# A change to a kernel

A Trainium2 kernel in raw Bass. Each change is traced through the code before it is run; then its result is given, and at the end why.

## The inputs

From the reference program:

~~~python
D_MODEL = 1024
BATCH = 1
SEQ = 512
DEPTH = 1
N_META = 16
BLOCK = 128
MLA_HEADS = 8
QK_NOPE = 64
QK_ROPE = 32
V_HEAD = 64
Q_LORA = 256
KV_LORA = 128
ROPE_THETA = 10000.0
MLA_WIDTH = MLA_HEADS * V_HEAD
CONV_CH = 512
CONV_K = 31
CONV_WIDTH = CONV_CH
MIX_WIDTH = MLA_WIDTH + CONV_WIDTH
IN_COLS = 2 * CONV_CH + Q_LORA + KV_LORA + QK_ROPE
N_KEYS = 128
N_EXPERTS = N_KEYS * N_KEYS
PEER_HEADS = 8
PEER_DK = 128
PEER_DK_HALF = PEER_DK // 2
PEER_TOPK = 16
PEER_CHUNK = 128
NORM_EPS = 1e-6
DEPTH_2 = 2
N_A_LAYERS = DEPTH_2 // 2
N_B_LAYERS = DEPTH_2 - N_A_LAYERS
CONV_WIDTH_2 = 3
FFN_HIDDEN = -(-8 * D_MODEL // (3 * 256)) * 256
N_HEADS = 16
N_KV_GROUPS = 4
HEADS_PER_GROUP = N_HEADS // N_KV_GROUPS
HEAD_DIM = 64
L_CMP = 32
D_CMP = 16
L_SLC = 64
N_SEL = 16
WINDOW = 512
CMP_HIDDEN = 256
Q_BLOCK = 64
N_KV_SETS = 6
RMS_EPS = 1e-5
NEG_INF = -1e30
FORCE_BONUS = 1e4
_drawn_inputs = setup_inputs
def setup_inputs(seed=0):
    out = dict(first_inputs(seed))
    for name, value in second_inputs(seed + 1).items():
        if name != "x":
            out[name + "_2"] = value
    return out
def setup_inputs(seed=0):
    import zlib
    import numpy as np
    out = dict(_drawn_inputs(seed))
    spreads = {}
    factors = {'g_q': 3.397,
     'b_conv_ln': 3.054,
     'g_out_attn': 3.25,
     'g_out_conv': 3.24,
     'g_ffn_norm': 7.147,
     'kv_norm_2': 8.0,
     'cmp_pe_k_2': 22.827,
     'cmp_pe_v_2': 60.604,
     'b_norm_2': 8.0,
     'f_norm_2': 3.506}
    for name, (base, spread) in spreads.items():
        noise = np.random.default_rng([zlib.crc32(name.encode()), seed]).standard_normal(out[name].shape)
        drawn = base * np.exp(spread * noise) if base else spread * noise
        out[name] = __import__('jax').numpy.asarray(drawn.astype(out[name].dtype))
    for name, factor in factors.items():
        out[name] = (out[name] * factor).astype(out[name].dtype)
    return out
~~~

## The kernel

This version passes the check below. Parts that the changes do not touch are left out, as marked.

~~~python
from contextlib import ExitStack
import numpy as np
import concourse.bass as bass
from concourse import mybir
F32 = mybir.dt.float32
F32R = mybir.dt.float32r
F16 = mybir.dt.float16
U32 = mybir.dt.uint32
ALU = mybir.AluOpType
ACT = mybir.ActivationFunctionType
AX = mybir.AxisListType.X
P = 128
D = 1024
DT = D // P
SEQ = 512
NMETA = 16
# ... lines 17 to 19 left out
ST = SEQ // P
# ... lines 21 to 28 left out
CT = CC // P
CK = 31
NK = 128
PH = 8
# ... lines 33 to 37 left out
FT = F // P
NH = 16
NG = 4
HPG = NH // NG
HD = 64
LC = 32
DC = 16
NC = (SEQ - LC) // DC + 1
CH = 256
EPS2 = 1e-5
# ... lines 48 to 61 left out
class Lined:
    def __init__(self, nc, ctx, prefix=""):
        self.nc, self.ctx, self.prefix, self.n = nc, ctx, prefix, 0
    def __call__(self, name, shape, dt=F32):
        made = self.ctx.enter_context(self.nc.sbuf_tensor(self.prefix + name, shape, dt))
        over = -(-self.nc.sbuf_base // 32) * 32 % LINE
        if over:
            self.n += 1
            self.ctx.enter_context(self.nc.sbuf_tensor(f"{self.prefix}fill{self.n}_{name}", [P, (LINE - over) // 4], F32))
# ... lines 71 to 73 left out
        self.eng, self.sem, self.n = eng, sem, 0
    def step(self, ins):
        self.n += 1
        return ins.then_inc(self.sem, 1)
    def wait(self):
        self.eng.wait_ge(self.sem, self.n)
    def link(self, ins):
        self.step(ins)
        self.wait()
# ... lines 83 to 85 left out
        sb = Lined(nc, ctx)
# ... lines 87 to 90 left out
        self.ones = sb("ones", [P, P])
# ... lines 92 to 97 left out
    def part(self, name):
        return Part(self.feed, name)
    def gain(self, name, j):
        c = GCOL[name] + j
        return self.gains[:, c:c + 1]
    def real(self, j):
        return self.hT[:, j, NMETA:T1]
# ... lines 105 to 122 left out
class Stage:
    def __init__(self, kit, name):
        self.kit, self.nc, self.name = kit, kit.nc, name
# ... lines 126 to 135 left out
    def sb(self, name, shape, dt=F32):
        return Lined(self.nc, self.ctx, f"{self.name}_")(name, shape, dt)
    def banks(self, n=8):
        return self.ctx.enter_context(self.nc.psum_tensor(f"{self.name}_psum", [P, n, 512], F32))
    def sem(self, name):
        self.sems.append(self.nc.alloc_semaphore(f"{self.name}_{name}"))
        return self.sems[-1]
# ... lines 143 to 147 left out
        self.hi = sb("w_hi", [P, self.SLOTS, D], F32R)
        self.lo = sb("w_lo", [P, self.SLOTS, D], F32R)
        self.into = [ctx.enter_context(nc.semaphore(f"w_in{i}")) for i in range(self.SLOTS)]
        self.rounded = ctx.enter_context(nc.semaphore("w_rounded"))
        self.split = ctx.enter_context(nc.semaphore("w_split"))
        self.done = ctx.enter_context(nc.semaphore("w_done"))
        self.tiles, self.first, self.count = [], {}, {}
        for name, tiles in parts:
# ... lines 156 to 166 left out
    def round_to(self, act, m):
        for n in range(self.n_rounded, min(m, len(self.tiles))):
            c, x = self.tiles[n].shape[1], n % self.SLOTS
            act.wait_ge(self.into[x], 16 * (n // self.SLOTS + 1))
            if n >= self.SLOTS:
                act.wait_ge(self.done, n - self.SLOTS + 1)
            act.activation(self.hi[:, x, 0:c], self.buf[:, x, 0:c], ACT.Copy).then_inc(self.rounded, 1)
        self.n_rounded = max(self.n_rounded, min(m, len(self.tiles)))
    def split_to(self, eng, m):
        for n in range(self.n_split, min(m, len(self.tiles))):
            c, x = self.tiles[n].shape[1], n % self.SLOTS
            if self.splitter is not eng and n:
                eng.wait_ge(self.split, n)
            self.splitter = eng
            eng.wait_ge(self.rounded, n + 1)
            eng.tensor_tensor(self.lo[:, x, 0:c], self.buf[:, x, 0:c], self.hi[:, x, 0:c].bitcast(F32),
                              ALU.subtract).then_inc(self.split, 1)
        self.n_split = max(self.n_split, min(m, len(self.tiles)))
# ... lines 185 to 192 left out
    def round_to(self, act, m):
        self.feed.round_to(act, self.first + m)
    def split_to(self, eng, m):
        self.feed.split_to(eng, self.first + m)
# ... lines 197 to 204 left out
def tile(key, rhs=None, ks=DT, need=None, start=True, stop=True, by=None):
    start = start and by is None
    return dict(by=by, key=key, rhs=rhs, ks=range(ks) if isinstance(ks, int) else ks, need=need, start=start, stop=stop)
class SplitLinear:
    def __init__(self, st, slots, tiles, part, name="lin"):
        self.slots, self.tiles, self.ring = slots, tiles, part
        assert part.count >= len(tiles)
        self.index, self.place = {}, []
        s = -1
        for n, x in enumerate(tiles):
            s += x["start"]
            self.place.append(s)
            if x["stop"]:
                self.index[x["key"]] = n
        self.done = part.feed.done
        self.free = [st.sem(f"{name}_free{i}") for i in range(len(slots))]
        self.uses = s + 1
    def run(self, pe, only=None):
        for n, x in enumerate(self.tiles):
            if only is not None and not only(n):
                continue
            whi, wlo = self.ring.take(pe, n)
            if x["by"] is not None:
                x["by"](pe, whi, wlo).then_inc(self.done, 1)
                continue
            use = self.place[n]
            s = use % len(self.slots)
            if x["start"] and use >= len(self.slots):
                pe.wait_ge(self.free[s], use // len(self.slots))
            for i, k in enumerate(x["ks"]):
                if x["need"] is not None:
                    pe.wait_ge(x["need"][0], x["need"][1](k))
                c = slice(i * P, (i + 1) * P)
                for half, pair in enumerate(x["rhs"](k)):
                    mm = product(pe, self.slots[s][:, half, 0:pair[0].shape[-1]], (whi[:, c], wlo[:, c]), pair,
                                 x["start"] and i == 0, x["stop"] and i == len(x["ks"]) - 1)
            mm.then_inc(self.done, 1)
    def all_free(self, pe):
        for s in range(len(self.slots)):
            pe.wait_ge(self.free[s], len([u for u in range(self.uses) if u % len(self.slots) == s]))
    def arrived(self, eng, key):
        n = self.index[key]
        self.ring.done_by(eng, n + 1)
        s = self.place[n] % len(self.slots)
        return self.slots[s], self.free[s]
def rounding(lin, act, key):
    n = lin.index[key]
    lin.ring.round_to(act, min(n + 2, lin.ring.count))
    there = lin.arrived(act, key)
    lin.ring.round_to(act, min(n + 3, lin.ring.count))
    return there
class Split:
    def __init__(self, hi, lo):
        self.hi, self.lo = hi, lo
# ... lines 259 to 273 left out
    def __init__(self, st, name, src, dst, n, width, eps, gain, ps, parts, need=None, bufs=None, split=None):
        self.kit = st.kit
        self.src, self.dst, self.n, self.eps, self.gain = src, dst, n, eps, gain
        self.ps, self.parts, self.need, self.dim, self.split = ps, parts, need, n * P, split
        self.width = width
        sq, rs, tmp = bufs or (st.sb(f"{name}_sq", [P, 2, width]), st.sb(f"{name}_rs", [P, width]), None)
# ... lines 280 to 282 left out
        self.sq, self.rs = sq[:, :, 0:width], rs[:, 0:width]
# ... lines 284 to 294 left out
    def on_act(self, act, meanwhile=None):
        self.squares(act)
        if meanwhile is not None:
            meanwhile()
        self.take_root(act)
# ... lines 300 to 310 left out
    def on_pe(self, pe):
        for j in range(self.n):
            pe.wait_ge(self.squared, j + 1)
            for i, x in enumerate(self.cols(self.sq[:, j % 2, :])):
                mm = pe.matmul(self.ps[:, i, 0:x.shape[-1]], self.kit.ones[:, :], x,
                               start=(j == 0), stop=(j == self.n - 1))
            mm.then_inc(self.summed, 1)
    def on_dve(self, dve, own):
        self.variance(dve)
        self.finish(dve, own)
# ... lines 321 to 329 left out
    def scale(self, dve, own, src, gain, split, out):
        if split is None:
            for j in range(self.n):
                dve.scalar_tensor_tensor(out=self.dst(j), in0=src(j), scalar=gain(j), in1=self.rs,
                                         op0=ALU.mult, op1=ALU.mult).then_inc(out, 1)
            dve.wait_ge(out, self.n)
            return
        to, at = split
        for j in range(self.n + 2):
            if j < self.n:
                own.step(dve.scalar_tensor_tensor(out=self.tmp[:, j % 3, :], in0=src(j), scalar=gain(j),
                                                  in1=self.rs, op0=ALU.mult, op1=ALU.mult))
            if 0 <= j - 1 < self.n:
                own.step(to.write_hi(dve, at(j - 1), self.tmp[:, (j - 1) % 3, :]))
            if j >= 2:
                own.step(to.write_lo(dve, at(j - 2), self.tmp[:, (j - 2) % 3, :]))
            own.wait()
            if j >= 2:
                dve.nop().then_inc(out, 1)
class Late:
    def __init__(self, st, name, src, n, eps, gain, ps, need=None, square_gain=None, like=None, bufs=None):
        self.kit, self.src, self.n, self.eps, self.gain = st.kit, src, n, eps, gain
        self.ps, self.need, self.square_gain = ps, need, square_gain
# ... lines 353 to 365 left out
        self.split = st.sem(f"{name}_split")
        self.after = like
    def on_act(self, act, j0, j1):
        for j in range(j0, j1):
            if self.need is not None:
                act.wait_ge(self.need[0], self.need[1](j))
            if j >= 2:
                act.wait_ge(self.added, max(j - 1, 2))
            elif self.after is not None:
                act.wait_ge(self.after.added, self.n - 1 + j)
            if self.square_gain is None:
                act.activation(self.sq[:, j % 2, :], self.src(j), ACT.Square).then_inc(self.squared, 1)
            else:
                act.activation(self.sq[:, j % 2, :], self.src(j), ACT.Square, scale=self.square_gain(j)).then_inc(self.squared, 1)
    def root_on_act(self, act):
        act.wait_ge(self.var, 1)
        act.activation(self.rs[:, :], self.rs[:, :], ACT.Sqrt).then_inc(self.root, 1)
    def on_pool(self, pool, j0, j1):
        for j in range(j0, j1):
            pool.wait_ge(self.squared, j + 1)
            if j == 1:
                pool.tensor_tensor(self.total[:, :], self.sq[:, 0, :], self.sq[:, 1, :], ALU.add).then_inc(self.added, 2)
            elif j > 1:
                pool.wait_ge(self.added, j)
                pool.tensor_tensor(self.total[:, :], self.total[:, :], self.sq[:, j % 2, :], ALU.add).then_inc(self.added, 1)
    def on_pe(self, pe):
        pe.wait_ge(self.added, self.n)
        pe.matmul(self.ps, self.kit.ones[:, :], self.total[:, :], start=True, stop=True).then_inc(self.summed, 1)
    def high_on_act(self, act, to, j0=0, j1=None):
        for j in range(j0, self.n if j1 is None else j1):
            if self.need is not None:
                act.wait_ge(self.need[0], self.need[1](j))
            act.activation(to.hi[:, j, :], self.src(j), ACT.Copy, scale=self.gain(j)).then_inc(self.high, 1)
    def low_on_dve(self, dve, to, j0=0, j1=None):
        for j in range(j0, self.n if j1 is None else j1):
            dve.wait_ge(self.high, j + 1)
            dve.scalar_tensor_tensor(out=to.lo[:, j, :], in0=self.src(j), scalar=self.gain(j),
                                     in1=to.hi[:, j, :].bitcast(F32), op0=ALU.mult, op1=ALU.subtract)\
               .then_inc(self.split, 1)
    def root_on_dve(self, dve):
        dve.wait_ge(self.summed, 1)
        dve.tensor_scalar(self.rs[:, :], self.ps, 1.0 / (self.n * P), self.eps, ALU.mult, ALU.add).then_inc(self.var, 1)
        dve.wait_ge(self.root, 1)
        dve.reciprocal(self.rs[:, :], self.rs[:, :]).then_inc(self.made, 1)
        dve.wait_ge(self.made, 1)
def one_bank_slots(ps, first, n):
    return [ps[:, first + i:first + i + 1, :] for i in range(n)]
# ... lines 413 to 416 left out
class Conv:
    def __init__(self, kit, src, acc):
        self.kit, self.src, self.acc = kit, src, acc
# ... lines 420 to 423 left out
    def run(self, dve, own, m, there=CT):
        for _ in range(m):
            left = [c for c in range(there) if self.taps[c] < CK]
            if not left:
                return
            c = left[sum(self.taps) % len(left)]
            k = self.taps[c]
            src, acc = self.src[:, c, NMETA + k:NMETA + k + SEQ], self.acc[:, c, :]
            w = self.kit.gain("conv_w", k * CT + c)
            if self.last[c]:
                dve.wait_ge(own.sem, self.last[c])
            if k:
                ins = dve.scalar_tensor_tensor(out=acc, in0=src, scalar=w, in1=acc, op0=ALU.mult, op1=ALU.add)
            else:
                ins = dve.tensor_scalar(acc, src, w, self.kit.gain("conv_b", c), ALU.mult, ALU.add)
            own.step(ins)
            self.taps[c], self.last[c] = k + 1, own.n
def front(kit, out):
    nc, t = kit.nc, kit.t
    with Stage(kit, "front") as st:
        ps = st.banks()
        hn = out["hn"]
# ... lines 446 to 455 left out
        side = st.sem("side_loaded")
# ... lines 457 to 464 left out
        kn = Norm(st, "kn", lambda j: ckv[:, :], lambda j: ckv[:, :], 1, T1, EPS1,
# ... lines 466 to 468 left out
        tiles = []
# ... lines 470 to 478 left out
        lin = SplitLinear(st, two_bank_slots(ps, 0, 3), tiles, kit.part("front"))
# ... lines 480 to 488 left out
        with nc.Block() as block:
# ... lines 490 to 503 left out
            def _(pe):
# ... lines 505 to 524 left out
                for j in range(ST + 1):
                    if j >= 2:
                        pe.wait_ge(kv_free, HEADS // 2 + j - 1)
                    lo, m = (NMETA + j * P, P) if j < ST else (0, NMETA)
# ... lines 529 to 617 left out
                        own.step(dve.tensor_tensor(out["qT"][NOPE:DQ, 4 * c + a, :], rot[a * ROPE:(a + 1) * ROPE, 0, 0:SEQ],
                                                   rot[a * ROPE:(a + 1) * ROPE, 1, 0:SEQ], ALU.add))
# ... lines 620 to 622 left out
class Attention:
    def __init__(self, st, items, s_slots, pt_slots, o_slots, pcols, flush, lag=2, negated=False):
        self.items, self.st = items, st
# ... lines 626 to 641 left out
    def on_pe(self, pe, between=None):
# ... lines 643 to 677 left out
    def on_act(self, act, between=None):
# ... lines 679 to 711 left out
    def on_dve(self, dve, between=None):
        it, s, n_items = self.items, self.s, len(self.items)
        own = Count(dve, s["steps"])
# ... lines 715 to 734 left out
                    dve.tensor_reduce(self.nm[:, cn], S[:, x["lo"]:x["hi"]], AX, ALU.min).then_inc(s["maxed"], 1)
                else:
                    own.link(dve.tensor_reduce(self.mx[:, cn], S[:, x["lo"]:x["hi"]], AX, ALU.max))
                    dve.tensor_scalar(self.nm[:, cn], self.mx[:, cn], -x["scale"], None, ALU.mult)\
# ... lines 739 to 746 left out
                    dve.tensor_scalar(pr, pr, self.rl[:, c], y["gate"], ALU.mult, ALU.mult).then_inc(s["scaled"], 1)
# ... lines 748 to 753 left out
def mla(kit, io):
    nc = kit.nc
    with Stage(kit, "mla") as st:
        ps = st.banks()
# ... lines 758 to 761 left out
        for hp in range(HEADS // 2):
            for j in range(ST):
                for h in (2 * hp, 2 * hp + 1):
                    keys = (j + 1) * P
                    items.append(dict(
                        q=io["qT"][:, h, j * P:(j + 1) * P],
                        ks=[(io["kT"][:, h, 0:NMETA], off), (io["kT"][:, h, NMETA:NMETA + keys], 512)],
                        lo=off, hi=512 + keys, mask=(512 + j * P, kit.tri[:, :]),
# ... lines 770 to 789 left out
        with nc.Block() as block:
# ... lines 791 to 807 left out
            def _(act):
                def silu():
                    for c in range(CT):
                        act.wait_ge(ln.out, c + 1)
                        act.activation(acc[:, c, :], acc[:, c, :], ACT.Silu, bias=kit.gain("b_conv_ln", c),
                                       scale=kit.gain("g_conv_ln", c)).then_inc(silu_done, 1)
# ... lines 814 to 850 left out
def peer(kit, io):
# ... lines 852 to 854 left out
    with Stage(kit, "peer") as st:
        ps = st.banks()
        xn, idx, gate = io["xn"], io["idx"], io["gate"]
# ... lines 858 to 862 left out
        qT = at("qT", 4096, [P, PH, SEQ])
# ... lines 864 to 880 left out
        raw = Split(at("raw_hi", 20480, [P, DT, SEQ], F32R), at("raw_lo", 36864, [P, DT, SEQ], F32R))
# ... lines 882 to 905 left out
        total = nc.alloc_sbuf_tensor_at("peer_fn_total", [P, SEQ], F32, offset=io["mixT_at"] + 12288)
# ... lines 907 to 924 left out
        gcopied = st.sem("gates_copied")
# ... lines 926 to 944 left out
        fn = Late(st, "fn", kit.real, DT, EPS1, lambda j: kit.gain("g_ffn_norm", j), ps[:, 4, :],
                  need=(hsum, lambda j: j + 1), bufs=(Ao[:, 0:2, :], Ao[:, 2, :], total))
        tiles = [tile(("o", n), lambda k: [mix.pair(slice(None), k)], need=(mix_split, lambda k: k + 1)) for n in range(DT)]
        tiles += [tile(("q", n), lambda k: [raw.pair(slice(None), k)], need=(fn.split, lambda k: k + 1))
                  for n in range(DT)]
        lin = SplitLinear(st, one_bank_slots(ps, 0, 4), tiles, kit.part("peer"))
# ... lines 951 to 969 left out
        with nc.Block() as block:
# ... lines 971 to 1043 left out
            def _(pe):
# ... lines 1045 to 1049 left out
                def score(j, half):
                    pe.wait_ge(s_copied, 4 * j + 2 * half)
                    for h in range(PH):
                        lo = half * (P // 2)
# ... lines 1054 to 1168 left out
            def _(dve):
# ... lines 1170 to 1332 left out
                def second_of(s):
# ... lines 1334 to 1338 left out
                    else:
                        ins = dve.scalar_tensor_tensor(out=acc[:, :], in0=G[:, u % ROWS, :], scalar=share[:, s:s + 1],
# ... lines 1341 to 1384 left out
def short(kit):
    nc, t = kit.nc, kit.t
    with Stage(kit, "short") as st:
        ps = st.banks()
        hn = Split(st.sb("hn_hi", [P, DT, SEQ], F32R), st.sb("hn_lo", [P, DT, SEQ], F32R))
# ... lines 1390 to 1394 left out
        vc = st.sb("vc", [P, 2, SEQ])
# ... lines 1396 to 1402 left out
        tiles = []
# ... lines 1404 to 1408 left out
        lin = SplitLinear(st, one_bank_slots(ps, 0, 6), tiles, kit.part("short"))
        gained = st.sem("gains_made")
        with nc.Block() as block:
# ... lines 1412 to 1433 left out
            def _(act):
# ... lines 1435 to 1446 left out
                for i in range(DT):
# ... lines 1448 to 1450 left out
                    act.activation(cbuf[:, i % 2, :], slot[:, 0, :], ACT.Copy).then_inc(copied, 1)
                    act.wait_ge(copied, i + 1)
                    act.nop().then_inc(free, 1)
                lin.ring.round_to(act, len(tiles) + 2)
            @block.vector
            def _(dve):
# ... lines 1457 to 1467 left out
                dve.tensor_scalar(an.rs[:, :], an.rs[:, :], EPS2, None, ALU.add).then_inc(an.var, 1)
# ... lines 1469 to 1473 left out
                for i in range(DT):
# ... lines 1475 to 1477 left out
                    dve.nop().then_inc(free, 1)
                    own.link(dve.tensor_tensor(cv[:, i % 2, 2:], vc[:, i % 2, :], scale2[:, :], ALU.mult))
                    dve.scalar_tensor_tensor(out=kit.real(i), in0=kit.real(i), scalar=kit.gain("g_final", i),
                                             in1=gf.rs[:, :], op0=ALU.mult, op1=ALU.mult).then_inc(normed, 1)
# ... lines 1482 to 1488 left out
                    dve.nop().then_inc(free, 1)
# ... lines 1490 to 1492 left out
                for n in range(DT):
# ... lines 1494 to 1496 left out
                    dve.tensor_tensor(kit.real(n), kit.real(n), slot[:, 0, :], ALU.add).then_inc(added, 1)
                    dve.wait_ge(added, n + 1)
                    dve.nop().then_inc(free, 1)
def ffn(kit, layer, final=None):
    nc, t = kit.nc, kit.t
    with Stage(kit, f"ffn{layer}") as st:
        ps = st.banks()
        hn = Split(st.sb("hn_hi", [P, DT, SEQ], F32R), st.sb("hn_lo", [P, DT, SEQ], F32R))
# ... lines 1505 to 1518 left out
        tiles = []
# ... lines 1520 to 1522 left out
        for n in range(DT):
            for a, b in DOWN:
                tiles.append(tile(("d", n), lambda k: [mid.pair(slice(None), k)], ks=range(a, b),
                                  need=(mixed, lambda k: k + 1), start=(a == 0), stop=(b == FT)))
        lin = SplitLinear(st, one_bank_slots(ps, 0, 7), tiles, kit.part(f"ffn{layer}"))
        with nc.Block() as block:
            @block.sync
            def _(sp):
                lin.ring.load_to(sp, len(tiles) + 3)
                if last is not None:
                    for j in range(DT):
                        sp.wait_ge(last.out, j + 1)
                        sp.dma_start(final[j * P:(j + 1) * P, :], kit.real(j)).then_inc(stored, 16)
# ... lines 1536 to 1550 left out
            def _(act):
# ... lines 1552 to 1556 left out
                for i in range(FT):
# ... lines 1558 to 1563 left out
                    act.activation(silu[:, i % 2, :], gates[:, i % 2, :], ACT.Silu).then_inc(silued, 1)
                lin.ring.round_to(act, len(tiles) + 2)
                if last is not None:
                    last.on_act(act)
            @block.vector
            def _(dve):
                own = Count(dve, own_sem)
                fn.low_on_dve(dve, hn)
                fn.root_on_dve(dve)
                for i in range(FT):
                    slot, free = lin.arrived(dve, ("g", i))
                    if i >= 2:
                        dve.wait_ge(silued, i - 1)
                    dve.tensor_tensor(gates[:, i % 2, :], slot[:, 0, :], fn.rs[:, :], ALU.mult).then_inc(g_scaled, 1)
                    dve.wait_ge(g_scaled, i + 1)
                    dve.nop().then_inc(free, 1)
                    slot, free = lin.arrived(dve, ("u", i))
                    if i >= 2:
                        dve.wait_ge(multiplied, i - 1)
                    dve.tensor_tensor(ups[:, i % 2, :], slot[:, 0, :], fn.rs[:, :], ALU.mult).then_inc(u_scaled, 1)
                    dve.wait_ge(u_scaled, i + 1)
                    dve.nop().then_inc(free, 1)
                    dve.wait_ge(silued, i + 1)
                    if i >= 2:
                        dve.wait_ge(mixed, i - 1)
                    dve.tensor_tensor(prod[:, i % 2, :], ups[:, i % 2, :], silu[:, i % 2, :], ALU.mult)\
                       .then_inc(multiplied, 1)
                    dve.wait_ge(multiplied, i + 1)
                    own.link(mid.write_hi(dve, (slice(None), i), prod[:, i % 2, :]))
                    mid.write_lo(dve, (slice(None), i), prod[:, i % 2, :]).then_inc(mixed, 1)
                for n in range(DT):
                    slot, free = lin.arrived(dve, ("d", n))
                    dve.tensor_tensor(kit.real(n), kit.real(n), slot[:, 0, :], ALU.add).then_inc(added, 1)
                    dve.wait_ge(added, n + 1)
                    dve.nop().then_inc(free, 1)
                if last is not None:
                    last.on_dve(dve, own)
def nsa_in(kit, io):
    nc, t = kit.nc, kit.t
# ... lines 1603 to 1610 stand in the diff
        w2 = st.sb("w2", [P, 2, 2, HD])
        pe2 = st.sb("pe2", [P, 2, LC])
        hid = st.sb("hid", [P, 2, NG * NC])
        hid4 = st.sb("hid4", [P, 2, NG, HPG * KC])
# ... lines 1615 to 1621 stand in the diff
        def values(i):
# ... lines 1623 to 1628 stand in the diff
                        x = hn.pair(slice(None), k, slice(j * P, (j + 1) * P))
                        mm = product(pe, ps[:, 4 + j, :], x, (whi[:, c], wlo[:, c]), k == 0, k == DT - 1)
# ... lines 1631 to 1637 stand in the diff
                    mm = product(pe, ps[:, 4, j * 3 * NH:(j + 1) * 3 * NH],
                                 hn.pair(slice(None), k, slice(j * P, (j + 1) * P)), (whi[:, c], wlo[:, c]),
# ... lines 1640 to 1656 stand in the diff
                    sp.dma_start(io["qT"][HD:HD + 2, h, :], t["c_qrows"][2 * h:2 * h + 2, :]).then_inc(side, 16)
                for g in range(NG):
                    for b in range(2):
                        sp.dma_start(io["kT"][HD:HD + 2, b, g, :], t["c_krows"]).then_inc(side, 16)
# ... lines 1661 to 1760 stand in the diff
                                X[:, kind, win, g, :, :], raw[:, g, :].rearrange("p (n r) -> p n r", r=DC)[:, :, 0:DC:2],
                                pe2[:, kind, win * DC:(win + 1) * DC:2].unsqueeze(1)
# ... lines 1763 to 1770 stand in the diff
         [(1, 1, 1), (1, 2, 1), (1, 3, 1), (1, 3, 3)])
SUMS = ([(0, 0, 0, 0)], [(0, 1, 1, 0), (0, 3, 3, 384)], [(0, 2, 2, 0), (1, 2, 2, 256)], [(1, 0, 0, 0)],
        [(1, 1, 1, 0), (1, 3, 3, 384)])
NK5 = len(SEGMENTS)
KC = 32
def nsa(kit, io):
    nc, t = kit.nc, kit.t
    with Stage(kit, "nsa") as st:
        ps = st.banks()
        q, k, v = io["qT"], io["kT"], io["v"]
        R = HD + 2
        q2 = Split(nc.alloc_sbuf_tensor_at("nsa_q_hi", [R, NH, SEQ], F32R, offset=kit.feed.at),
                   nc.alloc_sbuf_tensor_at("nsa_q_lo", [R, NH, SEQ], F32R, offset=io["qT_at"]))
        k2 = Split(st.sb("k_hi", [R, 2, NG, SEQ], F32R),
                   nc.alloc_sbuf_tensor_at("nsa_k_lo", [R, 2, NG, SEQ], F32R, offset=io["kT_at"]))
        v2 = Split(st.sb("v_hi", [P, ST, 2 * NG * HD], F32R),
                   nc.alloc_sbuf_tensor_at("nsa_v_lo", [P, ST, 2 * NG * HD], F32R, offset=io["v_at"]))
        kc2 = Split(st.sb("kc_hi", [R, NG, KC], F32R), st.sb("kc_lo", [R, NG, KC], F32R))
        vc2 = Split(nc.alloc_sbuf_tensor_at("nsa_vc_hi", [P, HPG, NG * HD], F32R, offset=kit.feed.at + NH * SEQ * 4),
                    st.sb("vc_lo", [P, HPG, NG * HD], F32R))
        ident, tri = st.sb("ident", [P, P], F32R), st.sb("tri", [P, P], F32R)
        vis = st.sb("vis", [P, ST, HPG * KC], F32R)
        mask4 = st.sb("mask4", [P, HPG])
        PR = 2 * NK5
        probs = st.sb("probs", [P, PR, SEQ])
        probs_c = st.sb("probs_c", [P, SEQ])
        XS = 4
# ... lines 1798 to 1800 left out
        least_c, sums_c, over_c = (st.sb(n, [P, ST * HPG]) for n in ("least_c", "sums_c", "over_c"))
# ... lines 1802 to 1820 left out
        ones = [0 if h is None else 1 for g, h, i in units]
# ... lines 1822 to 1842 left out
        with nc.Block() as block:
# ... lines 1844 to 1848 left out
            def _(pe):
# ... lines 1850 to 1854 left out
                def score(n):
# ... lines 1856 to 1872 left out
                    else:
                        for b, j, col in SEGMENTS[i]:
                            n_keys = keys_of(j)
# ... lines 1876 to 1895 left out
                def add(n):
# ... lines 1897 to 1901 left out
                    if i == 0:
                        if h >= 2:
                            pe.wait_ge(flushed, h - 1)
                        if h == 0:
                            pe.wait_ge(vc_made, 2 * HPG)
# ... lines 1907 to 1923 left out
            def _(act):
                def high(src, to, at):
                    act.activation(to.hi[at], src, ACT.Copy).then_inc(hi_made, 1)
                act.activation(kc2.hi[:, :, 0:NC], io["kc"][:, :, :], ACT.Copy).then_inc(hi_made, 1)
                for x in prepared(0)[:HPG]:
                    high(*x)
                act.activation(ident[:, :], kit.ident[:, :], ACT.Copy).then_inc(hi_made, 1)
                act.activation(tri[:, :], io["tri"][:, :], ACT.Copy).then_inc(hi_made, 1)
                act.wait_ge(vis_in, 16)
                act.activation(vis[:, :, :].rearrange("p j n -> p (j n)"), probs_c[:, :], ACT.Copy).then_inc(hi_made, 1)
                for x in prepared(0)[HPG:]:
                    high(*x)
                for s in range(n_units + TL_ + 4):
                    if s < n_units:
                        g, h, i = units[s]
                        if h is None:
                            act.wait_ge(subbed, g + 1)
                            act.activation(probs_c[:, :], probs_c[:, :], ACT.Exp, scale=-1.0).then_inc(exped_c, 1)
                        else:
# ... lines 1943 to 1948 left out
                            for e, (b, j, col) in enumerate(SEGMENTS[i]):
                                c = slice(col, col + keys_of(j))
                                act.activation(probs[:, m % PR, c], ps[:, s % SB, c], ACT.Exp, bias=least[:, s % 4, e:e + 1],
                                               scale=-1.0, accum_out=sums[:, s % 4, e:e + 1]).then_inc(exped, 1)
# ... lines 1953 to 2004 left out
                dve.tensor_scalar(kc2.hi[:, :, NC:KC], io["kc"][:, :, 0:1], 0.0, None, ALU.mult).then_inc(lo_first, 1)
                dve.tensor_scalar(kc2.lo[:, :, NC:KC], io["kc"][:, :, 0:1], 0.0, None, ALU.mult).then_inc(lo_first, 1)
                dve.wait_ge(hi_made, 1)
                dve.tensor_tensor(kc2.lo[:, :, 0:NC], io["kc"][:, :, :], kc2.hi[:, :, 0:NC].bitcast(F32), ALU.subtract)\
# ... lines 2009 to 2071 left out
                            own.link(dve.tensor_scalar(vc2.hi[:, a, :], io["vc"][:, :], mask4[:, a:a + 1], None, ALU.mult))
                            dve.nop().then_inc(vc_made, 1)
                            dve.scalar_tensor_tensor(out=vc2.lo[:, a, :], in0=io["vc"][:, :], scalar=mask4[:, a:a + 1],
                                                     in1=vc2.hi[:, a, :].bitcast(F32), op0=ALU.mult, op1=ALU.subtract)\
# ... lines 2076 to 2080 left out
def nsa_out(kit, io):
    nc, t = kit.nc, kit.t
    with Stage(kit, "nsaout") as st:
        ps = st.banks()
        attn = Split(st.sb("attn_hi", [P, DT, SEQ], F32R), st.sb("attn_lo", [P, DT, SEQ], F32R))
        split = st.sem("attn_split")
        lin = SplitLinear(st, one_bank_slots(ps, 0, 6),
                          [tile(("o", n), lambda k: [attn.pair(slice(None), k)], need=(split, lambda k: k + 1))
                           for n in range(DT)], kit.part("nsaout"))
# ... lines 2090 to 2114 left out
        kit = Kit(nc, t, ctx)
# ... lines 2116 to 2170 left out
        ffn(kit, 1, final=out)
# ... lines 2172 to 2203 left out
def lay_out(i):
# ... lines 2205 to 2246 left out
    w1 = np.stack([i["cmp_w1_k_2"], i["cmp_w1_v_2"]]).reshape(2, LC // 2, P, CH)
    a["cmp_w1"] = w1.transpose(0, 2, 1, 3).reshape(2 * P, LC // 2 * CH)
    w2 = np.stack([i["cmp_w2_k_2"], i["cmp_w2_v_2"]]).reshape(2, 2, P, HD)
# ... lines 2250 to 2268 left out
~~~

## The check

Each version is built for the chip and then run in the instruction-level simulator with its race detector on. The run must end, and the outputs must be finite and agree with the reference within bounds. A version can fail by a data race, a semaphore race, a deadlock, NaN or inf, wrong values, a read of memory that it has not written, or a refusal by the build. The simulator fills memory that was never written with NaN and refuses most reads of bytes that still belong to an earlier tile.

## Change 1, to the kernel above

~~~diff
--- before.py
+++ after.py
@@ -1603,8 +1603,8 @@
     with Stage(kit, "nsain") as st:
         ps = st.banks()
         hn = Split(st.sb("hn_hi", [P, DT, SEQ], F32R), st.sb("hn_lo", [P, DT, SEQ], F32R))
-        kn = Norm(st, "kn", kit.real, None, DT, SEQ, EPS2, lambda j: kit.gain("kv_norm_2", j),
-                  ps[:, 7:8, :], 1, split=(hn, lambda j: (slice(None), j)))
+        kn = Late(st, "kn", kit.real, DT, EPS2, lambda j: kit.gain("kv_norm_2", j), ps[:, 7, :])
+        rs_tok = st.sb("rs_tok", [P, ST])
         raw = st.sb("raw", [P, NG, SEQ])
         X = st.sb("X", [P, 2, 2, NG, SEQ // DC, DC // 2])
         w1 = st.sb("w1", [P, LC // 2, CH])
@@ -1615,7 +1615,8 @@
         hid4_empty = st.sem("hid4_empty")
         side = st.sem("side_loaded")
         w1_in = [st.sem("w1k_loaded"), st.sem("w1v_loaded")]
-        b_out = st.sem("b_normed")
+        b_high, b_out = st.sem("b_high"), st.sem("b_split")
+        tok_sum, tok_var, tok_root, tok_made = (st.sem(n) for n in ("tok_sum", "tok_var", "tok_root", "tok_made"))
         x_made, hid_done, hid_silu, c_done, c_copied = (st.sem(n) for n in
                                                         ("x_made", "hid_done", "hid_silu", "c_done", "c_copied"))
         vcopied, gcopied = st.sem("v_copied"), st.sem("g_copied")
@@ -1623,6 +1624,7 @@
             def by(pe, whi, wlo):
                 if i == 0:
                     pe.wait_ge(kn.var, 1)
+                    pe.wait_ge(tok_var, 1)
                 for half in range(2):
                     k, c = 2 * i + half, slice(half * SEQ, (half + 1) * SEQ)
                     for j in range(ST):
@@ -1631,7 +1633,7 @@
                 return mm
             return by
         def gates(pe, whi, wlo):
-            pe.wait_ge(vcopied, 1)
+            pe.wait_ge(vcopied, ST)
             for j in range(ST):
                 for k in range(DT):
                     c = slice(k * 3 * NH, (k + 1) * 3 * NH)
@@ -1640,17 +1642,19 @@
                                  k == 0, k == DT - 1)
             return mm
         x = lambda k: [hn.pair(slice(None), k)]
-        tiles = [tile(("k", n), x, need=(kn.out, lambda k: k + 1)) for n in range(8)]
+        tiles = [tile(("k", n), x, need=(kn.split, lambda k: k + 1)) for n in range(8)]
         tiles += [tile(("v", i), by=values(i)) for i in range(DT // 2)]
         n_keys = len(tiles)
         tiles += [tile(("q", n), x, need=(b_out, lambda k: k + 1)) for n in range(DT)] + [tile("gates", by=gates)]
-        lin = SplitLinear(st, one_bank_slots(ps, 0, 4), tiles, kit.part("nsain"))
+        lin = SplitLinear(st, one_bank_slots(ps, 0, 2), tiles, kit.part("nsain"))
         own_sem = st.sem("vector_steps")
         act_sem = st.sem("scalar_steps")
+        k_out, q_out = st.sem("k_out"), st.sem("q_out")
         with nc.Block() as block:
             @block.sync
             def _(sp):
                 lin.ring.load_to(sp, 3)
+                sp.dma_start(w1[:, :, :], t["cmp_w1"][0:P, :].rearrange("p (m c) -> p m c", c=CH)).then_inc(w1_in[0], 16)
                 sp.dma_start(w2[:, :, :, :], t["cmp_w2"].rearrange("p (a c n) -> p a c n", a=2, c=2)).then_inc(side, 16)
                 sp.dma_start(pe2[:, :, :], t["cmp_pe"].rearrange("p (a l) -> p a l", a=2)).then_inc(side, 16)
                 for h in range(NH):
@@ -1661,100 +1665,123 @@
                 sp.dma_start(io["kc"][HD:HD + 2, :, :], t["c_crows"].rearrange("r (g n) -> r g n", g=NG)).then_inc(side, 16)
                 sp.dma_start(io["tri"][:, :], t["c_tri2"]).then_inc(side, 16)
                 sp.dma_start(io["vis"][:, :, :, :], t["c_vis"].rearrange("p (a j n) -> p a j n", a=2, j=ST)).then_inc(side, 16)
-                sp.dma_start(w1[:, :, :], t["cmp_w1"][0:P, :].rearrange("p (m c) -> p m c", c=CH)).then_inc(w1_in[0], 16)
                 lin.ring.load_to(sp, len(tiles))
             n_side = 16 * (3 + NH + 2 * NG + 2)
             @block.tensor
             def _(pe):
-                kn.on_pe(pe)
-                lin.run(pe, lambda n: n < n_keys)
-                pe.wait_ge(side, n_side)
-                pe.wait_ge(vcopied, ST)
-                for kind in range(2):
+                def hidden(kind):
                     pe.wait_ge(w1_in[kind], 16)
                     pe.wait_ge(x_made, kind + 1)
+                    if kind:
+                        pe.wait_ge(hid_silu, 2)
                     for c in range(2):
                         for m in range(LC // 2):
                             win, r = m // (DC // 2), m % (DC // 2)
-                            mm = pe.matmul(ps[:, 5 + c, 0:NG * NC], w1[:, m, c * P:(c + 1) * P],
+                            mm = pe.matmul(ps[:, 2 + c, 0:NG * NC], w1[:, m, c * P:(c + 1) * P],
                                            X[:, kind, win, :, win:win + NC, r], start=(m == 0), stop=(m == LC // 2 - 1))
                     mm.then_inc(hid_done, 1)
-                    pe.wait_ge(hid_silu, 2 + 2 * HPG * kind)
-                    if kind == 0:
+                def kept_keys():
+                    pe.wait_ge(vcopied, ST)
+                    pe.wait_ge(side, n_side)
+                    pe.wait_ge(hid_silu, 2)
+                    for c in range(2):
+                        mm = pe.matmul(ps[0:HD, 5, 0:NG * NC], w2[:, 0, c, :], hid[:, c, :], start=(c == 0), stop=(c == 1))
+                    mm.then_inc(c_done, 1)
+                def kept_values():
+                    pe.wait_ge(hid_silu, 2 + 2 * HPG)
+                    for g in range(NG):
                         for c in range(2):
-                            mm = pe.matmul(ps[0:HD, 7, 0:NG * NC], w2[:, 0, c, :], hid[:, c, :],
+                            mm = pe.matmul(ps[:, 6, g * HD:(g + 1) * HD], hid4[:, c, g, :], w2[:, 1, c, :],
                                            start=(c == 0), stop=(c == 1))
-                        mm.then_inc(c_done, 1)
-                        pe.wait_ge(c_copied, 1)
-                    else:
-                        for g in range(NG):
-                            for c in range(2):
-                                mm = pe.matmul(ps[:, 7, g * HD:(g + 1) * HD], hid4[:, c, g, :],
-                                               w2[:, 1, c, :], start=(c == 0), stop=(c == 1))
-                        mm.then_inc(c_done, 1)
-                lin.run(pe, lambda n: n >= n_keys)
+                    mm.then_inc(c_done, 1)
+                lin.run(pe, lambda n: n < 3)
+                kn.on_pe(pe)
+                for j in range(ST):
+                    mm = pe.matmul(ps[:, 6, j:j + 1], kn.total[:, j * P:(j + 1) * P], kit.ones[:, 0:1], start=True, stop=True)
+                mm.then_inc(tok_sum, 1)
+                lin.run(pe, lambda n: 3 <= n < 8)
+                hidden(0)
+                lin.run(pe, lambda n: 8 <= n < n_keys)
+                hidden(1)
+                lin.run(pe, lambda n: n == n_keys)
+                kept_keys()
+                lin.run(pe, lambda n: n == n_keys + 1)
+                kept_values()
+                lin.run(pe, lambda n: n > n_keys + 1)
             @block.gpsimd
             def _(pool):
+                kn.on_pool(pool, 0, 2)
+                lin.ring.split_to(pool, 3)
+                kn.on_pool(pool, 2, DT)
+                lin.ring.split_to(pool, 4)
                 pool.memset(hid4[:, :, :, :], 0.0).then_inc(hid4_empty, 1)
                 lin.ring.split_to(pool, len(tiles))
             @block.scalar
             def _(act):
                 own = Count(act, act_sem)
-                kn.on_act(act, lambda: lin.ring.round_to(act, 2))
-                for n in (4, 5, 6, 7):
-                    slot, free = rounding(lin, act, ("k", n))
-                    for e in range(2):
-                        own.step(act.activation(io["kT"][0:HD, (n - 4) // 2, 2 * (n % 2) + e, :],
-                                                slot[e * HD:(e + 1) * HD, 0, :], ACT.Copy))
-                    own.wait()
-                    act.nop().then_inc(free, 1)
+                kn.high_on_act(act, hn)
+                lin.ring.round_to(act, 3)
+                kn.on_act(act, 0, DT)
+                lin.ring.round_to(act, 5)
+                kn.root_on_act(act)
+                act.wait_ge(tok_var, 1)
+                act.activation(rs_tok[:, :], rs_tok[:, :], ACT.Sqrt).then_inc(tok_root, 1)
+                for n in range(4, 8):
+                    rounding(lin, act, ("k", n))
+                act.wait_ge(hid_done, 1)
+                act.dma_start(w1[:, :, :], t["cmp_w1"][P:2 * P, :].rearrange("p (m c) -> p m c", c=CH)).then_inc(w1_in[1], 16)
+                for c in range(2):
+                    act.activation(hid[:, c, :], ps[:, 2 + c, 0:NG * NC], ACT.Silu).then_inc(hid_silu, 1)
                 rounding(lin, act, ("v", DT // 2 - 1))
+                for j in range(DT):
+                    act.activation(hn.hi[:, j, :], kit.real(j), ACT.Copy, scale=kit.gain("b_norm_2", j)).then_inc(b_high, 1)
+                act.wait_ge(tok_made, 1)
                 for j in range(ST):
-                    act.activation(io["v"][:, j, :], ps[:, 4 + j, :], ACT.Copy).then_inc(vcopied, 1)
-                for kind in range(2):
-                    act.wait_ge(hid_done, kind + 1)
-                    if kind == 0:
-                        act.dma_start(w1[:, :, :], t["cmp_w1"][P:2 * P, :].rearrange("p (m c) -> p m c", c=CH))\
-                           .then_inc(w1_in[1], 16)
-                        for c in range(2):
-                            act.activation(hid[:, c, :], ps[:, 5 + c, 0:NG * NC], ACT.Silu).then_inc(hid_silu, 1)
-                    else:
-                        act.wait_ge(hid4_empty, 1)
-                        for c in range(2):
-                            for a in range(HPG):
-                                act.activation(hid4[:, c, :, a * KC:a * KC + NC],
-                                               ps[:, 5 + c, 0:NG * NC].rearrange("p (g n) -> p g n", n=NC), ACT.Silu)\
-                                    .then_inc(hid_silu, 1)
-                    act.wait_ge(c_done, kind + 1)
-                    if kind == 0:
-                        act.activation(io["kc"][0:HD, :, :].rearrange("p g n -> p (g n)"), ps[0:HD, 7, 0:NG * NC],
+                    act.activation(io["v"][:, j, :], ps[:, 4 + j, :], ACT.Copy, scale=rs_tok[:, j:j + 1]).then_inc(vcopied, 1)
+                act.wait_ge(hid_done, 2)
+                act.wait_ge(hid4_empty, 1)
+                for c in range(2):
+                    for a in range(HPG):
+                        act.activation(hid4[:, c, :, a * KC:a * KC + NC],
+                                       ps[:, 2 + c, 0:NG * NC].rearrange("p (g n) -> p g n", n=NC), ACT.Silu)\
+                            .then_inc(hid_silu, 1)
+                for n in range(DT):
+                    rounding(lin, act, ("q", n))
+                    if n == 0:
+                        act.wait_ge(c_done, 1)
+                        act.activation(io["kc"][0:HD, :, :].rearrange("p g n -> p (g n)"), ps[0:HD, 5, 0:NG * NC],
                                        ACT.Copy).then_inc(c_copied, 1)
-                own.link(act.activation(io["vc"][:, :], ps[:, 7, 0:NG * HD], ACT.Copy))
-                for n in range(DT):
-                    slot, free = rounding(lin, act, ("q", n))
-                    for e in range(2):
-                        own.step(act.activation(io["qT"][0:HD, 2 * n + e, :], slot[e * HD:(e + 1) * HD, 0, :],
-                                                ACT.Copy, scale=-HD ** -0.5))
-                    own.wait()
-                    act.nop().then_inc(free, 1)
+                    if n == 1:
+                        act.wait_ge(c_done, 2)
+                        act.activation(io["vc"][:, :], ps[:, 6, 0:NG * HD], ACT.Copy).then_inc(c_copied, 1)
                 lin.ring.round_to(act, len(tiles))
                 lin.arrived(act, "gates")
-                own.link(act.activation(io["gate"][:, :, :].rearrange("p j n -> p (j n)"), ps[:, 4, 0:ST * 3 * NH],
-                                        ACT.Sigmoid))
+                for j in range(ST):
+                    act.activation(io["gate"][:, j, :], ps[:, 4, j * 3 * NH:(j + 1) * 3 * NH], ACT.Sigmoid,
+                                   scale=rs_tok[:, j:j + 1]).then_inc(gcopied, 1)
+                act.wait_ge(gcopied, ST)
+                act.wait_ge(c_copied, 2)
             @block.vector
             def _(dve):
                 own = Count(dve, own_sem)
-                kn.on_dve(dve, own)
+                kn.low_on_dve(dve, hn)
+                dve.wait_ge(tok_sum, 1)
+                dve.tensor_scalar(rs_tok[:, :], ps[:, 6, 0:ST], 1.0 / D, EPS2, ALU.mult, ALU.add).then_inc(tok_var, 1)
+                kn.root_on_dve(dve)
                 dve.wait_ge(side, n_side)
+                rs = kn.rs
                 for kind in range(2):
                     for n in range(2):
                         slot, free = lin.arrived(dve, ("k", 2 * kind + n))
                         for e in range(2):
-                            g = 2 * n + e
-                            own.step(dve.tensor_copy(raw[0:HD, g, :], slot[e * HD:(e + 1) * HD, 0, :]))
-                            own.step(dve.tensor_copy(raw[HD:P, g, 0:SEQ - 1], slot[e * HD:(e + 1) * HD, 0, 1:SEQ]))
+                            g, half = 2 * n + e, slice(e * HD, (e + 1) * HD)
+                            own.step(dve.tensor_tensor(raw[0:HD, g, :], slot[half, 0, :], rs[half, :], ALU.mult))
+                            own.step(dve.tensor_tensor(raw[HD:P, g, 0:SEQ - 1], slot[half, 0, 1:SEQ], rs[half, 1:SEQ], ALU.mult))
                         own.wait()
                         dve.nop().then_inc(free, 1)
+                    if kind == 0:
+                        dve.wait_ge(tok_root, 1)
+                        dve.reciprocal(rs_tok[:, :], rs_tok[:, :]).then_inc(tok_made, 1)
                     for win in range(2):
                         for g in range(NG):
                             own.step(dve.tensor_tensor(
@@ -1763,8 +1790,26 @@
                                 .to_broadcast([P, SEQ // DC, DC // 2]), ALU.add))
                     own.wait()
                     dve.nop().then_inc(x_made, 1)
-                lin.arrived(dve, ("v", DT // 2 - 1))
-                kn.scale(dve, own, kit.real, lambda j: kit.gain("b_norm_2", j), kn.split, b_out)
+                for n in range(4, 8):
+                    slot, free = lin.arrived(dve, ("k", n))
+                    for e in range(2):
+                        half = slice(e * HD, (e + 1) * HD)
+                        dve.tensor_tensor(io["kT"][0:HD, (n - 4) // 2, 2 * (n % 2) + e, :], slot[half, 0, :], rs[half, :], ALU.mult)\
+                           .then_inc(k_out, 1)
+                    dve.wait_ge(k_out, 2 * (n - 3))
+                    dve.nop().then_inc(free, 1)
+                for j in range(DT):
+                    dve.wait_ge(b_high, j + 1)
+                    dve.scalar_tensor_tensor(out=hn.lo[:, j, :], in0=kit.real(j), scalar=kit.gain("b_norm_2", j),
+                                             in1=hn.hi[:, j, :].bitcast(F32), op0=ALU.mult, op1=ALU.subtract).then_inc(b_out, 1)
+                for n in range(DT):
+                    slot, free = lin.arrived(dve, ("q", n))
+                    for e in range(2):
+                        half = slice(e * HD, (e + 1) * HD)
+                        dve.scalar_tensor_tensor(out=io["qT"][0:HD, 2 * n + e, :], in0=slot[half, 0, :], scalar=-HD ** -0.5,
+                                                 in1=rs[half, :], op0=ALU.mult, op1=ALU.mult).then_inc(q_out, 1)
+                    dve.wait_ge(q_out, 2 * (n + 1))
+                    dve.nop().then_inc(free, 1)
 SEGMENTS = ([(0, 3, 0)], [(0, 2, 0), (0, 0, 384)], [(0, 1, 0), (1, 1, 256)], [(1, 2, 0), (1, 0, 384)], [(1, 3, 0)])
 TURNS = ([(0, j, 0) for j in range(ST)], [(0, 1, 1), (0, 2, 1), (0, 3, 1), (0, 3, 3)],
          [(0, 2, 2), (0, 3, 2), (1, 2, 2), (1, 3, 2)], [(1, j, 0) for j in range(ST)],
~~~

### Trace

1. The diff, hunk by hunk.
- Setup: `kn` becomes `Late` on bank 7 (`ps[:, 7, :]`); new buffer `rs_tok` [P, 4].
- Semaphores: `b_high`, `b_out`, four `tok_*`.
- `values`: extra wait on `tok_var`. Banks 4 to 7.
- `gates`: waits `vcopied` for ST instead of 1. Bank 4.
- Tiles: need becomes `kn.split`; `lin` slots go from 4 banks to 2 (banks 0 and 1); new `k_out`, `q_out`.
- SP: the first `w1` load moves ahead of the side loads.
- PE: hidden products move to banks 2 and 3, kept keys to bank 5, kept values to bank 6, token sums to bank 6; three linear tiles are issued before `kn.on_pe`.
- Pool: squares are summed, with splits between.
- Scalar: gains into `hn.hi`, squares, roots, copies scaled by `rs_tok`.
- Vector: `hn.lo`, token variance, root, then the k tiles scaled by `rs`, kT, the second split, qT.

2. Pool and Scalar handshake in `Late`. The j=1 add increments `added` by 2, later ones by 1, so `added` is j+1 after trip j. Scalar at j=2 waits for max(1,2)=2 before rewriting sq slot 0, whose reader was the j=1 add. At j=4 it waits for 3, reached by the j=2 add that read slot 0. At j=7 it waits for 6, reached by j=5, the last reader of slot 1. Pool's own running total is guarded by `pool.wait_ge(self.added, j)`: at j=7 it wants 7, which j=6 supplies. This handshake closes.

3. Does Pool's `split_to(pool, 3)` between adds 1 and 2 block the squares? It needs `rounded` for tile 2 of the part. Scalar issues `lin.ring.round_to(act, 3)` before `kn.on_act(act, 0, DT)`, so the order is compatible. The value of SLOTS is left out. With 3 or more slots, tile 2 of the part needs only tiles of earlier parts done. Nothing printed stands against this.

4. `hn` producers for the first tiles. Scalar writes all eight `hn.hi` with `.then_inc(self.high, 1)`. Vector waits `self.high` for j+1, writes `to.lo[:, j, :]` and increments `split`. PE's need is `kn.split` at k+1, so it reaches 8 at k=7. Tiles 0 and 1 can therefore run before any root exists; the scale is applied later.

5. PE's first call is `lin.run(pe, lambda n: n < 3)`, which takes n=0, 1, 2. Each is `tile(("k", n), x, need=...)`, with `by` None, so `start` and `stop` stay True. In `SplitLinear.__init__`, `s += x["start"]` gives place 0, 1, 2. `one_bank_slots(ps, 0, 2)` returns two slots.
- n=0: use 0, slot 0, no wait on free.
- n=1: use 1, slot 1, no wait on free.
- n=2: use 2, slot 0, and `use >= len(self.slots)` is 2 >= 2, so PE executes `pe.wait_ge(self.free[0], 1)`.
Question: who raises `free[0]` to 1, and when?

6. The increments of `free[0]` are found by following `lin.arrived`. Scalar's `rounding(lin, act, ("k", n))` for n=4 to 7 now discards its result and increments no free. Its q loop likewise. Vector alone frees: `slot, free = lin.arrived(dve, ("k", 2 * kind + n))`, with kind=0 and n=0 first, then `dve.nop().then_inc(free, 1)`. That is the first increment of `free[0]`.

7. What does Vector need before that nop? In order:
- `kn.low_on_dve(dve, hn)`, met by Scalar alone.
- `dve.wait_ge(tok_sum, 1)`.
- the token variance, then `kn.root_on_dve(dve)`, which waits `summed` for 1 and `root` for 1.
- `dve.wait_ge(side, n_side)`, then the k tile.
`tok_sum` is incremented only by `mm.then_inc(tok_sum, 1)` on PE, after the ST one-column products. `summed` is incremented only in `kn.on_pe(pe)`. Both stand after `lin.run(pe, lambda n: n < 3)` in PE's stream.

8. Can PE reach those products while still held at tile 2? The wait is in PE's own instruction stream, ahead of `kn.on_pe`. The Trainium skill says that TensorE only pulls weight loads ahead and that matmuls start and complete in program order, so no later matmul passes it. The cycle is then: PE waits on `free[0]` >= 1, Vector must give it, Vector waits on `tok_sum` >= 1, PE must give it from behind its wait. With three slots the third tile would have had a fresh bank; with two it does not.

9. Might `free[0]` hold a value already? `self.free` is made by `st.sem(f"{name}_free{i}")`, a new `alloc_semaphore` of this stage. The stage's lines for entry and exit are left out, but a start value other than 0 would upset every count in the passing code as well, since its waits use `use // len(self.slots)` from zero. The wait is not met by another source.

10. Other places, in brief. Bank 6: token sums are read by Vector into `rs_tok` before `tok_var`, and `values(0)` waits for `tok_var`; bank 7's sum is read before `kn.var`, also waited for. Both close. `hidden(1)` rewrites banks 2 and 3 after `hid_silu` reaches 2, and the `w1` reload follows `hid_done` 1, with `w1_in[1]` guarding the new reads. Both close.

11. Kept keys write bank 5 after `vcopied` reaches 4, when Scalar has emptied banks 4 to 7; kept values write bank 6 after `hid_silu` 10, and the only later linear user of banks 4 to 7, the gates, uses bank 4. `hn.hi` is rewritten for the q tiles after the last v tile is done, and `hn.lo` after `b_high`; PE's q need is `b_out` at k+1. These close.

12. Space and legality. `Late` allocates sq and rs and one total row, against sq, rs and a three-row tmp in the split form of `Norm`, and `rs_tok` is 16 bytes, so growth is not in question. Each scaled product has one PSUM input (`slot[half, 0, :]`) and one SBUF input (`rs[half, :]`); Pool touches only SBUF. No printed line points to a refusal.

13. Weighing. The only fault found is the cycle in steps 5 to 8. It does not depend on timing: PE stops at the third k tile on every schedule, Vector stops before its first free, Scalar then stops at `kn.root_on_act`. All data before that point is ordered. The forecast is a deadlock in the nsain stage.

Verdict before the run: it deadlocks (chance of passing: 3 in 100).

### Result

The version deadlocked.

~~~text
DeadlockException: Deadlock detected!
simulate(): machine quiescent with 22 timeline(s) still parked — deadlock:
  core 0 I-22857: parked on SemWait { wait: SyncWait { sync_type: semaphore, id: 110, ant_name: Some("w_split"), wait_mode: sem_ge_imm, wait_value: Some(398), wait_reg: None }, receive_overhead_ns: 0 }
  core 0 I-22952: parked on SemWait { wait: SyncWait { sync_type: semaphore, id: 137, ant_name: Some("nsain_lin_free0"), wait_mode: sem_ge_imm, wait_value: Some(1), wait_reg: None }, receive_overhead_ns: 12 }
  core 0 I-23746: parked on SemWait { wait: SyncWait { sync_type: semaphore, id: 109, ant_name: Some("w_rounded"), wait_mode: sem_ge_imm, wait_value: Some(398), wait_reg: None }, receive_overhead_ns: 35 }
[cut]
~~~

## Trying a fix

Steps 5 to 8 found this fault. The line `nsain_lin_free0`, wait value 1, is step 5's PE wait. The two waits for 398, on `w_split` and `w_rounded`, likely belong to the stalled weight feed behind it. The message is cut, so the Vector line is unseen.

~~~diff
--- before.py
+++ after.py
@@ -1695,10 +1695,10 @@
                                            start=(c == 0), stop=(c == 1))
                     mm.then_inc(c_done, 1)
-                lin.run(pe, lambda n: n < 3)
+                lin.run(pe, lambda n: n < 2)
                 kn.on_pe(pe)
                 for j in range(ST):
                     mm = pe.matmul(ps[:, 6, j:j + 1], kn.total[:, j * P:(j + 1) * P], kit.ones[:, 0:1], start=True, stop=True)
                 mm.then_inc(tok_sum, 1)
-                lin.run(pe, lambda n: 3 <= n < 8)
+                lin.run(pe, lambda n: 2 <= n < 8)
                 hidden(0)
                 lin.run(pe, lambda n: 8 <= n < n_keys)
~~~

Only tiles 0 and 1, which need no free bank, now precede the sums, so Vector gets `tok_sum` and `summed` before tile 2 waits. The new risk is `round_to(act, 5)`: its fifth tile must not need a third finished product, which holds with three or more weight slots, likely here. Later free counts match: `q` tile 2 is use 10 and needs five frees, four from k and one from q. Chance of passing: 88 in 100.

The patched version passed the check.

The run confirms that two tiles ahead of the sums fit the two slots, and that the later bank and free counts close in the simulator; the patched version was not run on a chip. It cures the fault. It gives up only the third key tile's place before `kn.on_pe`. The try guessed at three or more weight slots; the run bears out that `round_to(act, 5)` needs no third finished product.

## Why change 1 failed

An engine must not wait for a slot whose release depends on work that stands later in its own stream. Before the change, `kn.on_pe(pe)` stood ahead of `lin.run`, and there were four slots, so the sums never stood behind a wait for a free bank.

The rule comes from the code's waits. The Trainium skill says that matmuls keep program order and names unsatisfiable waits as a hang cause, so a chip would hang too (not run).

The trace in hindsight. The forecast was right. Step 5 decided it, with 2 >= 2 at the third tile; steps 6 to 8 closed the cycle, and the printed `nsain_lin_free0` wait at 1 confirms it and settles step 9's doubt about a start value. Step 13's "Scalar then stops at `kn.root_on_act`" rested on the left-out SLOTS, but the patched version bears it out: there too `round_to(act, 5)` has to pass with two tiles finished, since tile 2 waits for the root. Step 12's buffer comparison rests in part on left-out lines of `Late` and `Norm`. The bank and order checks of steps 10 and 11 lie beyond the stall; the patched version, which leaves those lines alone, passed with them.

To carry over. When a change cuts the number of PSUM slots or issues tiles ahead of a reduction, count the tiles issued before it against the slots, and check that no wait on a free slot needs anything that the same engine issues later.
